# A change to a kernel

A Trainium2 kernel in raw Bass. Each change is traced through the code before it is run; then its result is given, and at the end why.

## The inputs

From the reference program:

~~~python
D_MODEL = 2048
BATCH = 1
SEQ = 256
DEPTH = 1
HEAD_DIM = 128
N_HEADS_FOX = 8
N_HEADS_DIL = 8
DIL_PATTERNS = ((128, 1), (512, 4), (2048, 16))
Q_BLOCK = 128
D_FF = 5632
CONV_WIDTH = 3
EPS = 1e-6
NEG_INF = -1e30
W_FOX = N_HEADS_FOX * HEAD_DIM
W_DIL = N_HEADS_DIL * HEAD_DIM
IN_SPLITS = (W_FOX, W_FOX, W_FOX, N_HEADS_FOX, W_DIL, W_DIL, W_DIL, D_MODEL, D_MODEL)
IN_COLS = sum(IN_SPLITS)
kernel_name = "hybrid_fox_dilated_convffn"
_drawn_inputs = setup_inputs
def setup_inputs(seed: int = 0) -> dict:
    key = jax.random.key(seed)
    ks = jax.random.split(key, 20)
    f32 = jnp.float32
    def nrm(k, shape, scale):
        return jax.random.normal(k, shape, f32) * scale
    return {
        "x": jax.random.normal(ks[0], (BATCH, SEQ, D_MODEL), f32),
        "g_attn": 1.0 + nrm(ks[1], (DEPTH, D_MODEL), 0.02),
        "w_in": nrm(ks[2], (DEPTH, D_MODEL, IN_COLS), D_MODEL ** -0.5),
        "b_forget": 3.0 + nrm(ks[3], (DEPTH, N_HEADS_FOX), 0.5),
        "g_q_fox": 1.0 + nrm(ks[4], (DEPTH, N_HEADS_FOX, HEAD_DIM), 0.02),
        "g_k_fox": 1.0 + nrm(ks[5], (DEPTH, N_HEADS_FOX, HEAD_DIM), 0.02),
        "g_q_dil": 1.0 + nrm(ks[6], (DEPTH, N_HEADS_DIL, HEAD_DIM), 0.02),
        "g_k_dil": 1.0 + nrm(ks[7], (DEPTH, N_HEADS_DIL, HEAD_DIM), 0.02),
        "w_br_fox": nrm(ks[8], (DEPTH, W_FOX, D_MODEL), W_FOX ** -0.5),
        "w_br_dil": nrm(ks[9], (DEPTH, W_DIL, D_MODEL), W_DIL ** -0.5),
        "w_out": nrm(ks[10], (DEPTH, D_MODEL, D_MODEL), D_MODEL ** -0.5),
        "g_ffn": 1.0 + nrm(ks[11], (DEPTH, D_MODEL), 0.02),
        "w_up": nrm(ks[12], (DEPTH, D_MODEL, 2 * D_FF), D_MODEL ** -0.5),
        "w_conv": nrm(ks[13], (DEPTH, CONV_WIDTH, 2 * D_FF), CONV_WIDTH ** -0.5),
        "b_conv": nrm(ks[14], (DEPTH, 2 * D_FF), 0.02),
        "w_down": nrm(ks[15], (DEPTH, D_FF, D_MODEL), D_FF ** -0.5),
    }
def setup_inputs(seed=0):
    import zlib
    import numpy as np
    out = dict(_drawn_inputs(seed))
    spreads = {}
    factors = {'g_attn': 6.108,
     'g_q_fox': 8.0,
     'g_k_fox': 8.0,
     'g_q_dil': 8.0,
     'g_k_dil': 8.0,
     'g_ffn': 3.962,
     'b_conv': 3.969}
    for name, (base, spread) in spreads.items():
        noise = np.random.default_rng([zlib.crc32(name.encode()), seed]).standard_normal(out[name].shape)
        drawn = base * np.exp(spread * noise) if base else spread * noise
        out[name] = __import__('jax').numpy.asarray(drawn.astype(out[name].dtype))
    for name, factor in factors.items():
        out[name] = (out[name] * factor).astype(out[name].dtype)
    return out
~~~

## The kernel

This version passes the check below. Parts that the changes do not touch are left out, as marked.

~~~python
import numpy as np
from contextlib import ExitStack
import concourse.bass as bass
from concourse import mybir
P = 128
SEQ = 256
RT = SEQ // P
DM = 2048
HD = 128
NHEADS = 16
D_FF = 5632
NB = 512
KU = 2
UNIT = KU * NB
UPR = 8
KT = DM // P
# ... lines 17 to 22 left out
BLOCKS = D_FF // NB
CT = NB // P
RING = 6
QU = 2
HK = KU * QU
GATE_UNIT = 24
PAIRS = 7
QK = 3
PLAIN = UPR - 2 * QU
LATE = 4
STEPS = ("P3", "P1", "P7", "P6", "P5", "P2", "P4")
QX = 2 * QU
# ... lines 35 to 42 left out
def uses_before(i, q):
    return (PAIRS + 1 if q < QU else 0) + i - first_block(q)
def added_before(i, q):
    before = 2 * PAIRS + 2 if q < QU else 0
    return before + sum(1 if fourth_by_transfer(b, q) else 2 for b in range(first_block(q), i))
def by_transfer_before(i, q):
    return sum(fourth_by_transfer(b, q) for b in range(first_block(q), i))
def fourth_by_transfer(i, q):
    return i < FULL or i >= WHOLE and q in (0, QX - 1)
# ... lines 52 to 58 left out
    units = []
# ... lines 60 to 75 left out
OUT_UNIT = BR_UNIT + 4 * UPR
def out_units():
# ... lines 78 to 83 left out
    units = third(0) + product("P3") + third(1) + product("P1") + third(2) + product("P7") + product("P6")
    units += plain(0, 0) + product("P5") + plain(0, 1) + plain(1, 0) + product("P2") + plain(0, 2)
    return units + product("P4") + plain(0, 3) + plain(1, 1, 2, 3) + third(*range(3, UPR))
OUTS = out_units()
# ... lines 88 to 90 left out
FF_UNIT = OUT_UNIT + len(OUTS)
GATE_PARTS = ("P3", "P5", "P6")
# ... lines 93 to 104 left out
        unit = GATES[n - GATE_UNIT]
    elif OUT_UNIT <= n < FF_UNIT:
        unit = OUTS[n - OUT_UNIT]
# ... lines 108 to 126 left out
HEAD_UNITS = [(0, 0), (1, 0), (0, 1), (1, 1)] + [(R, u) for R in range(3) for u in range(UPR) if u > 1 or R == 2]
HEAD_AT = {unit: n for n, unit in enumerate(HEAD_UNITS)}
# ... lines 129 to 134 stand in the diff
        def down(u):
            block = i - 1 if u < LATE else i - 2
            if block < 0 or (i == BLOCKS - 1 and u == LATE - 1):
                return []
            return [("D", block, u)]
        def product(name, of=i):
            return [("S", of, name, q) for q in range(quarters(of))]
# ... lines 142 to 158 left out
        if i >= WHOLE:
            units += product("P3") + down(4) + product("P1") + product("P7") + down(5) + product("P6") + down(6)
            units += down(7) + product("P5") + down(0) + down(1) + product("P2")
            units += product("P4") + down(2) if i == BLOCKS - 1 else down(2) + product("P4") + down(3)
            continue
        units += product("P3") + some("P1", 0) + down(4) + some("P1", 1, 2) + some("P7", 0, 1) + down(5)
        units += some("P7", 2)
        units += product("P6") + down(6) + product("P5") + down(7) + plain(1, 0, 1) + down(0) + down(1)
# ... lines 167 to 178 stand in the diff
SHIFTED = (14, 15)
def seeded(i):
    return 0 <= i < BLOCKS - 2
def seeds_before(i, c):
# ... lines 183 to 188 stand in the diff
    before = raw_use(FF_UNIT - 1)[1] if slot_of(k) < RAW_SLOTS else 0
    return before + sum(slot_of(m) == slot_of(k) for m in range(k + 1))
LAST_OWN = ("P5", "P6", "P3", "P1")
LAST_STEPS = ("P3", "P1", "P6", "P5", "P7")
LAST_AT = {name: len(STEPS) + n + 1 for n, name in enumerate(LAST_STEPS)}
PART_AT = {name: n + 1 for n, name in enumerate(STEPS)}
# ... lines 195 to 198 left out
S_GATT = S_ID + P
S_GFFN = S_GATT + KT
# ... lines 201 to 203 left out
S_WC = S_SEL + 8
# ... lines 205 to 215 left out
def decoder_layer(nc, x, x_t, smalls, consts, w_in, w_fox, w_dil, w_out, w_up, w_down, decay_dram, out):
# ... lines 217 to 224 left out
    out_rows = out.rearrange("b (r p) n -> p (b r) n", p=P)
# ... lines 226 to 228 left out
    with ctx:
# ... lines 230 to 236 left out
        w_hi = sb("w_hi", [P, RING, KU, NB], f32r)
        w_lo = sb("w_lo", [P, RING, KU, NB], f32r)
# ... lines 239 to 245 left out
        work = sb("work", [P, 8192])
        odd = sb("odd", [P, 3072])
        tmp = sb("tmp", [P, RT, NB])
# ... lines 249 to 252 left out
        wf = sb("wf", [P, 2 * SEQ], f32r)
        st = sb("st", [P, 96])
        acc = ctx.enter_context(nc.psum_tensor("acc", [P, 8, 512], f32))
        bank = [acc[:, i, :] for i in range(8)]
# ... lines 257 to 263 left out
        xr = work[:, 4096:8192].rearrange("p (r n) -> p r n", r=RT)
# ... lines 265 to 280 left out
        silu = work[:, 1024:2048].rearrange("p (j s) -> p j s", j=CT)
# ... lines 282 to 294 left out
        def gate_part(name, kt, parts):
            if name in GATE_PARTS:
                part = parts[:, GATE_PARTS.index(name), kt, :]
                return part[:, 0:P], part[:, P:2 * P]
            if name in ("P1", "P7"):
                part = own[:, ("P1", "P7").index(name), kt, :]
# ... lines 301 to 318 left out
        own_more = own_parts[:, :].rearrange("p (b k s) -> p b k s", b=4, s=2 * P)
        def last_of(name, k):
            if name in LAST_OWN:
                part = own_more[:, LAST_OWN.index(name), k, :]
                return part[:, 0:P], part[:, P:2 * P]
            kt, r = {"P7": (12, 1), "P2": (14, 0), "P4": (14, 1)}[name]
            return actB[:, kt + k, r * P:r * P + P], actB[:, kt + k, SEQ + r * P:SEQ + r * P + P]
        def last_half(name, half):
# ... lines 327 to 332 stand in the diff
            return odd[:, m * HK * P:(m + 1) * HK * P].rearrange("p (k s) -> p k s", k=HK)
        decay_all = work[:, 4096:6144].rearrange("p (h s) -> p h s", s=SEQ)
        decay = work[0:8, 3072:3072 + SEQ]
        key_squares = work[:, 7168:8192].rearrange("p (r n) -> p r n", r=RT)
        key_rows = work[:, 3072:4096].rearrange("p (r n) -> p r n", r=RT)
# ... lines 338 to 365 left out
        x_at = [raw_x[:, q, :] for q in range(QU)] + [raw_at[6], raw_at[4]]
# ... lines 367 to 381 left out
        smalls_in, consts_in, wf_in, x_again, out_done = (
            sem("smalls_in"), sem("consts_in"), sem("wf_in"), sem("x_again"), sem("out_done"))
# ... lines 384 to 387 left out
        x_loaded = [sem(f"x_loaded{q}") for q in range(QX)]
        y_loaded = [sem(f"y_loaded{q}") for q in range(QX)]
        x_summed = [sem(f"x_summed{q}") for q in range(QX)]
        y_summed = [sem(f"y_summed{q}") for q in range(QX)]
        hi_done, lo_done, used = sem("hi_done"), sem("lo_done"), sem("unit_used")
# ... lines 393 to 411 left out
        y_added = [sem(f"y_added{q}") for q in range(QX)]
        p1_copied, v_copied, u0_copied, u1_copied = sem("p1_copied"), sem("v_copied"), sem("u0_copied"), sem("u1_copied")
        c11_done, c12_done, c21_done, c22_done = sem("c11_done"), sem("c12_done"), sem("c21_done"), sem("c22_done")
        gate_ready, val_ready, tap2, conv_done, silu_done = (
            sem("gate_ready"), sem("val_ready"), sem("tap2"), sem("conv_done"), sem("silu_done"))
        up_scaled = sem("up_scaled")
        h_made, h_part_hi, h_part_lo = sem("h_made"), sem("h_part_hi"), sem("h_part_lo")
        g_p1, g_v, g_u0, g_u1 = sem("g_p1"), sem("g_v"), sem("g_u0"), sem("g_u1")
        g_c11, g_c12, g_c21, g_c22 = sem("g_c11"), sem("g_c12"), sem("g_c21"), sem("g_c22")
        g_v7, g_sig, kept_hi, kept_lo = (
            sem("g_v7"), sem("g_sig"), sem("kept_hi"), sem("kept_lo"))
        a_ready, a_hi, a_lo, d_added = sem("a_ready"), sem("a_hi"), sem("a_lo"), sem("d_added")
        d_seeded = sem("d_seeded")
# ... lines 425 to 434 left out
        def _(sp):
# ... lines 436 to 468 left out
            def load_gate_b11(c, q):
                to = raw_x[:, q, :].rearrange("p (k n) -> p k n", k=KU)
                sp.dma_start(to, pair_tile(0, c, q)).then_inc(x_loaded[q], 16)
            def load_gate_b21(c, q):
                to = raw_x[:, q, :].rearrange("p (k n) -> p k n", k=KU)
                sp.dma_start(to, pair_tile(0, c, QU + q)).then_inc(x_loaded[q], 16)
# ... lines 475 to 479 left out
            def load_b11(i, q):
                sp.dma_start(x_at[q], up_tile(0, i, first_pair(q))).then_inc(x_loaded[q], 16)
            def load_b21(i, q):
                sp.dma_start(x_at[q], up_tile(0, i, second_pair(q))).then_inc(x_loaded[q], 16)
            def load_b22(i, q):
                sp.dma_start(y_at[q], up_tile(1, i, second_pair(q))).then_inc(y_loaded[q], 16)
            def load_unit(unit):
                s = slot_of(LOAD_AT[unit])
                to = raw_at[s]
                if unit[0] == "U":
# ... lines 490 to 495 stand in the diff
                    to = to.rearrange("p (k n) -> p k n", k=KU)
                sp.dma_start(to, src).then_inc(w_loaded[s], 16)
            for u in range(UPR):
# ... lines 499 to 513 left out
            sp.dma_start(xr[:, 0, :], x_rows[:, 0, :]).then_inc(x_in[0], 16)
            for u in range(2, UPR):
                load(1, u, 1024)
                if u == 3:
                    sp.dma_start(xr[:, 1, :], x_rows[:, 1, :]).then_inc(x_in[1], 16)
# ... lines 519 to 558 left out
            def load_out(k):
                unit = OUT_LOADS[k]
                if unit[0] == "G":
                    _, c, side, j = unit
                    src = pair_tile(side, c, 2 * QU + j)
                else:
                    src = pair_tile(2, PAIRS, unit[1])
                s = raw_use(OUT_AT[unit])[0]
                sp.dma_start(raw[:, s, :].rearrange("p (k n) -> p k n", k=KU), src).then_inc(w_loaded[s], 16)
            for k in range(RAW_SLOTS):
                sp.wait_ge(lo_done, OUT_UNIT - RAW_SLOTS + k)
                load_out(k)
            for n, unit in enumerate(OUTS, OUT_UNIT):
                if unit[0] != "H":
                    k = OUT_LOAD_AT[unit] + RAW_SLOTS
                    if k < len(OUT_LOADS):
                        sp.wait_ge(lo_done, n)
# ... lines 576 to 578 left out
                if name == "P5":
                    sp.wait_ge(lo_done, n)
                    load_gate_b21(c, q)
                elif name == "P2":
                    sp.wait_ge(y_added[q], 2 * c + 2)
                    load_b11(0, q)
                elif name == "P4":
                    sp.wait_ge(lo_done, n)
                    load_b22(0, q)
            sp.wait_ge(o_lo, NHEADS)
            for k in range(2):
                load_unit(LOADS[k])
# ... lines 591 to 597 stand in the diff
                        sp.wait_ge(lo_done, n)
                        load_unit(LOADS[k])
                    continue
                _, i, name, q = unit
                if unit == ("S", 1, "P6", 0):
                    sp.wait_ge(lo_done, n)
                    for k in SHIFTED:
                        load_unit(LOADS[next_in_slot(k)])
                if name == "P5":
                    sp.wait_ge(lo_done, n)
                    load_b21(i, q)
                elif name == "P2" and i + 1 < BLOCKS:
                    if fourth_by_transfer(i, q):
                        sp.wait_ge(lo_done, n)
                    else:
                        sp.wait_ge(y_added[q], added_before(i, q) + 2)
                    load_b11(i + 1, q)
                    if i == FULL - 1 and q == QU - 1:
                        sp.wait_ge(part_lo, len(STEPS))
                        load_b11(FULL, QU)
# ... lines 618 to 623 stand in the diff
                    if i == FULL - 1 and q == QU - 1:
                        sp.wait_ge(more_lo, len(STEPS))
                        load_b22(FULL, QU)
# ... lines 627 to 637 stand in the diff
            def rows_unit(n, act, kts, banks, first, last, row0=None, onto_seed=False):
                pe.wait_ge(lo_done, n)
                s = n % RING
                for r in range(RT):
                    for k, kt in enumerate(kts):
                        a_h = act[:, kt, r * P:(r + 1) * P]
                        a_l = act[:, kt, SEQ + r * P:SEQ + (r + 1) * P]
                        o = banks[r][:, :]
                        nc.tensor.matmul(o, lhsT=a_h, rhs=w_hi[:, s, k, :], start=first and k == 0, stop=False,
                                         skip_group_check=onto_seed)
                        nc.tensor.matmul(o, lhsT=a_h, rhs=w_lo[:, s, k, :], start=False, stop=False,
                                         skip_group_check=onto_seed)
                        mm = nc.tensor.matmul(o, lhsT=a_l, rhs=w_hi[:, s, k, :], start=False,
                                              stop=last and k == KU - 1, skip_group_check=onto_seed)
                    if row0 is not None and r == 0:
                        mm.then_inc(row0, 1)
                mm.then_inc(used, 1)
            def plain_unit(n, act, kts, o0, o1, u0_wait, rows=(0, 1)):
                pe.wait_ge(lo_done, n)
                s = n % RING
                for r in rows:
# ... lines 659 to 661 left out
                    for k, kt in enumerate(kts):
                        a_h = act[:, kt, r * P:(r + 1) * P]
                        a_l = act[:, kt, SEQ + r * P:SEQ + (r + 1) * P]
                        nc.tensor.matmul(o, lhsT=a_h, rhs=w_hi[:, s, k, :], start=False, stop=False,
                                         skip_group_check=True)
                        nc.tensor.matmul(o, lhsT=a_h, rhs=w_lo[:, s, k, :], start=False, stop=False,
                                         skip_group_check=True)
                        mm = nc.tensor.matmul(o, lhsT=a_l, rhs=w_hi[:, s, k, :], start=False,
# ... lines 670 to 672 left out
            def product_unit(n, name, q, o, first, last):
                pe.wait_ge(lo_done, n)
                s = n % RING
                for k in range(KU):
                    if q == QX - 1:
                        a_h, a_l = last_of(name, k)
                    else:
                        part = part_of(name)[:, KU * q + k, :] if q < QU else more_of(name)[:, k, :]
                        a_h, a_l = part[:, 0:P], part[:, P:2 * P]
                    nc.tensor.matmul(o, lhsT=a_h, rhs=w_hi[:, s, k, :], start=first and k == 0, stop=False,
                                     skip_group_check=True)
                    nc.tensor.matmul(o, lhsT=a_h, rhs=w_lo[:, s, k, :], start=False, stop=False,
                                     skip_group_check=True)
# ... lines 686 to 1016 left out
            def product(n, i, name, q):
                if q == 0:
# ... lines 1019 to 1028 left out
                    elif name == "P6":
                        pe.wait_ge(p1_copied, i + 1)
                    elif name == "P5":
                        pe.wait_ge(v_copied, i + 1)
                    elif name == "P2":
                        pe.wait_ge(p1_copied, i + 1)
# ... lines 1035 to 1044 left out
            def plain_up(n, i, side, j, rows=(0, 1)):
                if i == 0 and side == 1 and j % 2 == 0:
                    pe.wait_ge(plain_lo, j // 2 + 1)
                kt = KU * (2 * quarters(i) + j)
                o0, o1 = (bank[1], bank[0]) if side else (bank[2], bank[3])
                act = actA if kt < 3 * CT else actB
# ... lines 1051 to 1057 stand in the diff
                if u == 0:
                    pe.wait_ge(a_lo, i + 1)
                if u % 2 == 0:
                    if i == BLOCKS - 2 and c == 2:
                        pe.wait_ge(c12_done, BLOCKS)
# ... lines 1063 to 1081 stand in the diff
                        turn_val(BLOCKS - 1)
                    elif unit[2] == LATE and unit[1] < BLOCKS - 2:
                        turn_val(unit[1] + 1)
                    continue
                if unit[0] == "U":
# ... lines 1087 to 1112 left out
        def _(act):
            def high(n):
                if n >= UNITS:
                    return
                if pair_product(n):
                    _, c, name, q = pair_product(n)
                    src = raw_x[:, q, :] if name in ("P1", "P5", "P2") else raw_y[:, q, :]
                    if name == "P1":
                        act.wait_ge(x_loaded[q], 16 * (2 * c + 1))
                    elif name == "P5":
                        act.wait_ge(x_summed[q], 16 * (c + 1))
                    elif name == "P2":
                        act.wait_ge(x_loaded[q], 16 * (2 * c + 2))
# ... lines 1126 to 1129 left out
                    elif name == "P6":
                        act.wait_ge(y_added[q], 2 * c + 1)
                    else:
                        act.wait_ge(y_added[q], 2 * c + 2)
                elif n < FF_UNIT:
# ... lines 1135 to 1144 stand in the diff
                    blocks = uses_before(i, q)
                    y_sums = blocks + by_transfer_before(i, q)
                    if name == "P1":
                        act.wait_ge(x_loaded[q], 16 * (2 * blocks + 1))
                    elif name == "P5":
                        act.wait_ge(x_summed[q], 16 * (blocks + 1))
                    elif name == "P2":
                        act.wait_ge(x_loaded[q], 16 * (2 * blocks + 2))
# ... lines 1153 to 1156 left out
                    elif name == "P6":
                        act.wait_ge(y_added[q], added_before(i, q) + 1)
                    elif not fourth_by_transfer(i, q):
                        act.wait_ge(y_added[q], added_before(i, q) + 2)
                    else:
                        act.wait_ge(y_summed[q], 16 * (y_sums + 2))
                if n >= RING:
                    act.wait_ge(used, n - RING + 1)
# ... lines 1165 to 1532 left out
            def running_sum(n, unit):
# ... lines 1534 to 1558 left out
                elif unit == ("U", i, 0, plain_units(i) - 1):
# ... lines 1560 to 1562 left out
                    nc.scalar.activation(val[0], bank[2][:, :], ACT.Copy, scale=xrs2[:, 0:1]).then_inc(c11_done, 1)
                elif unit == ("U", i, 1, plain_units(i) - 1):
# ... lines 1565 to 1567 left out
                    nc.scalar.activation(gate[1], bank[0][:, :], ACT.Copy, scale=xrs2[:, 1:2]).then_inc(u1_copied, 1)
            def seed_down(i, c):
# ... lines 1570 to 1572 left out
                else:
                    act.wait_ge(d_added, 8 * i + 2 * c)
                nc.scalar.activation(acc[:, 5:7, :], xr[:, :, c * NB:(c + 1) * NB], ACT.Copy).then_inc(d_seeded, 1)
            def down_out(n, unit):
                kind, i = unit[0], unit[1]
                if kind != "D" or unit[2] % 2 == 0:
                    return
                c = unit[2] // 2
                if seeded(i):
                    act.wait_ge(used, n + 1)
                    nc.scalar.activation(xr[:, :, c * NB:(c + 1) * NB], acc[:, 5:7, :], ACT.Copy).then_inc(d_added, RT)
# ... lines 1584 to 1592 stand in the diff
                    x2t_copy(3, bank[4:6])
                    plain_high(3)
                elif unit == ("S", 1, "P7", 1):
                    newest_tap(0, 1)
                elif unit == ("S", 1, "P5", QU - 1):
                    hidden_high(0)
                if unit == ("S", 1, "P6", 1):
                    high(n - 1 + RING)
                if unit != ("S", 1, "P6", 0):
                    high(n + RING)
                if unit == ("S", 0, "P5", QU - 1):
                    x2_squares(3)
# ... lines 1605 to 1610 stand in the diff
                    elif unit == ("D", BLOCKS - 2, LATE):
                        hidden_high(BLOCKS - 1)
                    elif unit[2] == 6 and unit[1] < BLOCKS - 2:
# ... lines 1614 to 1664 left out
        def _(dve):
            def low(n):
                if n >= UNITS:
                    return
                pair = pair_product(n)
                if pair:
                    _, c, name, q = pair
# ... lines 1672 to 1691 stand in the diff
                dve.wait_ge(scores, h + 1)
                parts = ((0, P), (P, 3 * P))
                if dil:
                    nc.vector.tensor_tensor(prob[:, :], bank[4][:, 0:3 * P], bias[:, :], ALU.add).then_inc(biased, 1)
                    dve.wait_ge(biased, h - 7)
                for i, (a, b) in enumerate(parts):
                    if dil:
                        t = nc.vector.reduce_max(mx[:, i:i + 1], prob[:, a:b], AX.X)
                    else:
                        t = nc.vector.tensor_tensor_reduce(out=prob[:, a:b], in0=bank[4][:, a:b], in1=bias[:, a:b],
                                                           scale=1.0, scalar=-3.0e38, op0=ALU.add, op1=ALU.max,
# ... lines 1703 to 1705 left out
                nc.vector.tensor_scalar(nmx, mx, -1.0, None, ALU.mult).then_inc(maxed, 1)
                dve.wait_ge(exped, h + 1)
                if dil:
                    for i, (a, b) in enumerate(parts):
                        t = nc.vector.tensor_tensor_reduce(out=prob[:, a:b], in0=prob[:, a:b], in1=count[:, a:b],
                                                           scale=1.0, scalar=0.0, op0=ALU.mult, op1=ALU.add,
# ... lines 1712 to 1731 left out
            def scaled_low(dst_src, kt, bank_half, gains, done):
                dst, src = dst_src
# ... lines 1734 to 1736 left out
            def part_low(name):
                dve.wait_ge(part_hi, PART_AT[name])
                hi, lo, part = part_of(name)[:, :, 0:P].bitcast(f32), part_of(name)[:, :, P:2 * P], fp32_part[name]
# ... lines 1740 to 2088 left out
            def x2_norm():
                dve.wait_ge(x2_sq, 8)
                nc.vector.tensor_reduce(out=xss, in_=ssp.rearrange("p (r c) -> p r c", r=RT), axis=AX.X,
                                        op=ALU.add).then_inc(sums_x, 1)
                dve.wait_ge(sums_x, 3)
                nc.vector.tensor_scalar(xms, xss, 1.0 / DM, EPS, ALU.mult, ALU.add).then_inc(ms_x, 1)
            def older_tap(i, side, tap):
# ... lines 2096 to 2107 left out
                t.then_inc(tap1 if tap else conv_done, 1)
            def hidden(i):
                dve.wait_ge(silu_done, i + 1)
                dve.wait_ge(conv_done, 2 * i + 2)
                nc.vector.tensor_tensor(silu, conv, silu, ALU.mult).then_inc(a_ready, 1)
            def hidden_low(i):
                dve.wait_ge(a_hi, i + 1)
                nc.vector.tensor_tensor(hidden_of(i)[:, :, SEQ:2 * SEQ], silu, hidden_of(i)[:, :, 0:SEQ].bitcast(f32),
# ... lines 2116 to 2125 stand in the diff
                    dve.wait_ge(used, n + 1)
                for r in range(RT):
                    if row0 and r == 1:
                        dve.wait_ge(used, n + 1)
                    part = xr[:, r, c * NB:(c + 1) * NB]
                    nc.vector.tensor_tensor(part, down_banks(i, c)[r][:, :], part, ALU.add).then_inc(d_added, 1)
# ... lines 2132 to 2134 left out
            def empty_banks(n, unit):
                kind, i = unit[0], unit[1]
                if kind == "D" and unit[2] % 2 == 1:
                    if not seeded(i):
                        add_down(n, i, unit[2] // 2)
                    if unit[2] == 1 and FULL <= i + 1 < BLOCKS:
                        dve.wait_ge(u1_copied, i + 2)
                        result(bank[3][:, :], nrs2[:, 1:2], gate[1], c22_done)
                elif unit == ("D", i, 0) and WHOLE <= i + 1 < BLOCKS:
                    dve.wait_ge(u0_copied, i + 2)
                    result(bank[1][:, :], xrs2[:, 0:1], gate[0], c12_done)
                elif unit == ("S", i, "P4", QX - 1) and i >= WHOLE:
                    dve.wait_ge(used, n + 1)
                    dve.wait_ge(v_copied, i + 1)
                    result(bank[3][:, :], xrs2[:, 1:2], val[1], c21_done)
                elif unit == ("D", i, 0) and 0 < i + 1 < FULL:
                    dve.wait_ge(u1_copied, i + 2)
                    result(bank[3][:, :], nrs2[:, 1:2], gate[1], c22_done)
                elif unit == ("U", i, 1, plain_units(i) - 1):
                    dve.wait_ge(used, n + 1)
                    dve.wait_ge(u0_copied, i + 1)
                    dve.wait_ge(up_scaled, 1)
                    result(bank[1][:, :], xrs2[:, 0:1], gate[0], c12_done)
                    if i == 0:
                        dve.wait_ge(u1_copied, 1)
                        dve.wait_ge(nrs_ready, 1)
                        result(bank[3][:, :], nrs2[:, 1:2], gate[1], c22_done)
                elif unit == ("U", 0, 0, 2) or unit == ("U", i, 0, plain_units(i) - 1) and i:
                    dve.wait_ge(used, AT["U", i, 0, plain_units(i) - 1] + 1)
                    dve.wait_ge(v_copied, i + 1)
                    dve.wait_ge(up_scaled, 2)
# ... lines 2166 to 2178 stand in the diff
                        older_tap(BLOCKS - 1, 1, 1)
                        older_tap(BLOCKS - 1, 1, 0)
                        hidden(BLOCKS - 1)
                    elif i == BLOCKS - 2 and u == LATE:
# ... lines 2183 to 2240 left out
        def _(pool):
# ... lines 2242 to 2310 left out
            def add_tile(side, i, kt_pair, to, done):
                nc.gpsimd.dma_start(to, w_up[1 - side, i, kt_pair, :, :], accum_op=ALU.add).then_inc(done, 16)
            for n, unit in enumerate(FFN, FF_UNIT):
# ... lines 2314 to 2316 left out
                if name == "P3":
                    pool.wait_ge(lo_done, n)
                    add_tile(1, i, first_pair(q), y_at[q], y_summed[q])
                elif name == "P7":
                    pool.wait_ge(y_added[q], added_before(i, q) + 1)
                    add_tile(1, i, first_pair(q), x_at[q], x_summed[q])
                elif name == "P6" and fourth_by_transfer(i, q):
                    pool.wait_ge(lo_done, n)
                    add_tile(0, i, second_pair(q), y_at[q], y_summed[q])
# ... lines 2326 to 2331 stand in the diff
    c[:, C_U:C_U + P] = i <= s
    c[:, C_M:C_M + P] = 1.0
    for n, d in enumerate((i - s, i - s + P, i - s)):
        at = slice(n * P, (n + 1) * P)
# ... lines 2336 to 2340 left out
def kernel(x, g_attn, w_in, b_forget, g_q_fox, g_k_fox, g_q_dil, g_k_dil, w_br_fox, w_br_dil, w_out, g_ffn,
# ... lines 2342 to 2344 left out
    def tiles(v):
# ... lines 2346 to 2359 left out
    up = np.ascontiguousarray(np.asarray(w_up)[0].reshape(UPR, KU, P, 2, BLOCKS, NB).transpose(3, 4, 0, 2, 1, 5))
    up = up.reshape(2, BLOCKS, UPR, P, UNIT)
# ... lines 2362 to 2374 left out
~~~

## The check

Each version is built for the chip and then run in the instruction-level simulator with its race detector on. The run must end, and the outputs must be finite and agree with the reference within bounds. A version can fail by a data race, a semaphore race, a deadlock, NaN or inf, wrong values, a read of memory that it has not written, or a refusal by the build. The simulator fills memory that was never written with NaN and refuses most reads of bytes that still belong to an earlier tile. The race detector takes semaphore waits and drains, with what follows from them, as order. Queue order serves between TensorE's matmuls and transposes, except in the row-tile case below; on another engine it does not order a compute instruction's write after an earlier compute instruction's read, whatever the distance. It also counts as data races, when nothing orders them, two engines on one PSUM bank and 32-partition quadrant, reads included; two matmuls from different row tiles of one tiling mode into one bank and quadrant; and two Pool instructions in which different Q7 cores both read or both write the same 16 partitions, the cores being counted from each operand's start partition. A wait on an engine's compute instruction covers its earlier compute instructions. Most reads of SBUF or PSUM bytes last written under another tensor's name are refused, padding included.

## Change 1, to the kernel above

~~~diff
--- before.py
+++ after.py
@@ -129,6 +129,13 @@
 ROUND_BANKS = ((2, 3), (0, 1), (2, 3))
 PAIR_LOADS_AT = {14: (1, 0), 17: (1, 1), 20: (0, 0), 23: (0, 1)}
 OUT_BANKS = {"P3": 3, "P1": 0, "P7": 2, "P6": 0, "P5": 0, "P2": 1, "P4": 2}
+TAIL_STEPS = ("P1", "P7", "P6", "P5", "P2", "P4", "P3")
+TAIL_BANKS = {"P1": 4, "P6": 4, "P5": 4, "P7": 7, "P4": 7, "P2": 2, "P3": 5}
+TAIL_TILE = {"P1": 4, "P2": 5, "P3": 7}
+TAIL_SUMS = {"P4": (0, (7, 6, 4, 5)), "P6": (1, (7, 6, 4)), "P7": (2, (7, 6)), "P5": (3, (4, 6))}
+TAIL_PARTS = ("P1", "P7", "P6", "P5", "P3")
+TAIL_MADE = {"P5": 13, "P6": 14, "P7": 15, "P3": 16}
+TAIL_STORES = ((0, 0), (1, 0), (1, 3), (0, 2), (1, 2), (0, 3), (0, 1), (1, 1))
 def ffn_units():
     units = []
     for i in range(BLOCKS):
@@ -167,12 +174,14 @@
         units += some("P2", 0, 1) + some("P4", 0, 1) + some("P2", 2) + some("P4", 2)
         units += plain(0, 0) + down(2) + plain(0, 1) + down(3)
     units += [("D", BLOCKS - 2, u) for u in range(LATE - 1, UPR)]
-    units += [("D", BLOCKS - 1, u) for u in range(UPR)]
+    units += [("D", BLOCKS - 1, u) for u in range(2)]
+    units += [("T", BLOCKS - 1, name) for name in TAIL_STEPS]
+    units += [("D", BLOCKS - 1, u) for u in range(2, LATE)]
     return units
 FFN = ffn_units()
 AT = {unit: FF_UNIT + m for m, unit in enumerate(FFN)}
 UNITS = FF_UNIT + len(FFN)
-LOADS = [unit for unit in FFN if unit[0] != "S"]
+LOADS = [unit for unit in FFN if unit[0] in ("U", "D", "O") or unit[0] == "T" and unit[2] in TAIL_TILE]
 LOAD_AT = {unit: m for m, unit in enumerate(LOADS)}
 FIRST_SLOTS = (8, 9, 0, 1, 2, 3)
 SLOTS = 10
@@ -183,6 +192,10 @@
     return 4 * i + c
 def slot_of(k):
     return FIRST_SLOTS[k % len(FIRST_SLOTS)]
+def tail_sum_loads(q):
+    return 2 * uses_before(BLOCKS, q) + 1
+def tail_sum_adds(q):
+    return uses_before(BLOCKS, q) + next(len(tiles) - 1 for at, tiles in TAIL_SUMS.values() if at == q)
 def next_in_slot(k):
     return next((m for m in range(k + 1, len(LOADS)) if slot_of(m) == slot_of(k)), len(LOADS))
 def load_count(k):
@@ -327,6 +340,15 @@
             if name in LAST_OWN:
                 return own_more[:, LAST_OWN.index(name), :, half * P:half * P + P]
             return actB[:, 12:14, half * SEQ + P:half * SEQ + 2 * P]
+        def tail_part(name):
+            if name == "P7":
+                return wf[:, :].rearrange("p (k s) -> p k s", k=KU)
+            return own_more[:, LAST_OWN.index(name), :, :]
+        t11, t21 = silu[:, 0:2, 0:P], silu[:, 0:2, P:SEQ]
+        t12, t22 = silu[:, 2:4, 0:P], silu[:, 2:4, P:SEQ]
+        def tail_sum(m):
+            return work[:, m * KU * P:(m + 1) * KU * P].rearrange("p (k s) -> p k s", k=KU)
+        fp32_tail = {"P1": t11, "P5": tail_sum(0), "P6": tail_sum(1), "P7": tail_sum(2), "P3": tail_sum(3)}
         def hidden_of(i):
             return actA[:, 2 * CT:3 * CT, :] if i % 2 else actA[:, 3 * CT:4 * CT, :]
         def sum_at(m):
@@ -490,6 +512,8 @@
                     src = up_tile(unit[2], unit[1], 2 * quarters(unit[1]) + unit[3])
                 elif unit[0] == "D":
                     src = w_down[unit[1], unit[2], :, :]
+                elif unit[0] == "T":
+                    src = w_down[unit[1], TAIL_TILE[unit[2]], :, :]
                 else:
                     _, c, u = unit
                     src = w_out_v[:, KU * u:KU * u + KU, NB * c:NB * c + NB]
@@ -591,7 +615,12 @@
             for k in range(RAW_SLOTS):
                 sp.wait_ge(lo_done, FF_UNIT - RAW_SLOTS + k)
                 load_unit(LOADS[2 + k])
+            def load_tail_base(q):
+                base = next(tiles[0] for at, tiles in TAIL_SUMS.values() if at == q)
+                sp.dma_start(x_at[q], w_down[BLOCKS - 1, base, :, :]).then_inc(x_loaded[q], 16)
             for n, unit in enumerate(FFN, FF_UNIT):
+                if unit[0] == "T" and unit[2] not in TAIL_TILE:
+                    continue
                 if unit[0] != "S":
                     k = next_in_slot(LOAD_AT[unit])
                     if k < len(LOADS) and LOAD_AT[unit] not in SHIFTED:
@@ -618,6 +647,12 @@
                     elif i == WHOLE - 1 and q == QX - 2:
                         sp.wait_ge(more_lo, LAST_AT["P5"])
                         load_b11(WHOLE, QX - 1)
+                elif name == "P2":
+                    if fourth_by_transfer(i, q):
+                        sp.wait_ge(lo_done, n)
+                    else:
+                        sp.wait_ge(y_added[q], added_before(i, q) + 2)
+                    load_tail_base(q)
                 elif name == "P4" and i + 1 < BLOCKS:
                     sp.wait_ge(lo_done, n)
                     load_b22(i + 1, q)
@@ -627,11 +662,10 @@
                     elif i == WHOLE - 1 and q == QX - 2:
                         sp.wait_ge(more_lo, LAST_AT["P5"])
                         load_b22(WHOLE, QX - 1)
-            for c in range(4):
-                for r in range(RT):
-                    sp.wait_ge(d_added, 8 * (BLOCKS - 1) + 2 * c + r + 1)
-                    sp.dma_start(out_rows[:, r, c * NB:(c + 1) * NB], xr[:, r, c * NB:(c + 1) * NB])\
-                        .then_inc(out_done, 16)
+            for m, (r, c) in enumerate(TAIL_STORES):
+                sp.wait_ge(d_added, 8 * (BLOCKS - 1) + m + 1)
+                sp.dma_start(out_rows[:, r, c * NB:(c + 1) * NB], xr[:, r, c * NB:(c + 1) * NB])\
+                    .then_inc(out_done, 16)
             sp.wait_ge(out_done, 16 * 4 * RT)
         @block.tensor
         def _(pe):
@@ -1051,7 +1085,7 @@
                 plain_unit(n, act, (kt, kt + 1), o0[:, :], o1[:, :], i + 1 if side and j == 0 else 0, rows)
             def down_pair(i, c):
                 at = 4 * (i - BLOCKS + 2) + c
-                pairs = {2: (0, 1), 3: (2, 3), 4: (5, 6), 5: (0, 1), 6: (2, 3), 7: (4, 7)}.get(at, (5, 6))
+                pairs = {2: (0, 1), 3: (2, 3), 4: (5, 6), 5: (0, 1)}.get(at, (5, 6))
                 return bank[pairs[0]], bank[pairs[1]]
             def down_unit(n, i, u):
                 c = u // 2
@@ -1063,19 +1097,52 @@
                         pe.wait_ge(u1_copied, BLOCKS)
                     elif i == BLOCKS - 2 and c == 3:
                         pe.wait_ge(c21_done, BLOCKS)
-                    elif i == BLOCKS - 1 and c < 3:
+                    elif i == BLOCKS - 1:
                         pe.wait_ge(d_added, 8 * i - 4 + 2 * c)
-                    elif i == BLOCKS - 1:
-                        pe.wait_ge(conv_done, 2 * BLOCKS)
                     elif seeded(i):
                         pe.wait_ge(d_seeded, seeds_before(i, c) + 1)
                     elif i or c:
                         pe.wait_ge(d_added, 8 * i + 2 * c)
-                last = i == BLOCKS - 1 and u == UPR - 1
+                last = n == UNITS - 1
                 k = KU * (u % 2)
                 rows_unit(n, hidden_of(i), (k, k + 1), down_pair(i, c), u % 2 == 0 and not seeded(i), u % 2 == 1,
                           row0_done if last else None, seeded(i))
+            def tail_product(n, name):
+                if name == "P1":
+                    pe.wait_ge(conv_done, 2 * BLOCKS)
+                elif name == "P6" or name == "P2":
+                    pe.wait_ge(p1_copied, BLOCKS + 1)
+                elif name == "P5":
+                    pe.wait_ge(g_v, PAIRS + 2)
+                elif name == "P4":
+                    pe.wait_ge(g_v7, PAIRS + 2)
+                elif name == "P3":
+                    pe.wait_ge(d_seeded, seeds_before(BLOCKS - 2, 0) + 1)
+                if name in TAIL_PARTS:
+                    pe.wait_ge(h_part_lo, 8 + TAIL_PARTS.index(name) + 1)
+                pe.wait_ge(lo_done, n)
+                o = bank[TAIL_BANKS[name]]
+                s = n % RING
+                for k in range(KU):
+                    if name in TAIL_PARTS:
+                        part = tail_part(name)[:, k, :]
+                        a_h, a_l = part[:, 0:P], part[:, P:2 * P]
+                    else:
+                        kt, at = KU + k, P if name == "P4" else 0
+                        a_h = hidden_of(BLOCKS - 1)[:, kt, at:at + P]
+                        a_l = hidden_of(BLOCKS - 1)[:, kt, SEQ + at:SEQ + at + P]
+                    first = name in ("P1", "P7") and k == 0
+                    nc.tensor.matmul(o, lhsT=a_h, rhs=w_hi[:, s, k, :], start=first, stop=False,
+                                     skip_group_check=True)
+                    nc.tensor.matmul(o, lhsT=a_h, rhs=w_lo[:, s, k, :], start=False, stop=False,
+                                     skip_group_check=True)
+                    mm = nc.tensor.matmul(o, lhsT=a_l, rhs=w_hi[:, s, k, :], start=False, stop=k == KU - 1,
+                                          skip_group_check=True)
+                mm.then_inc(used, 1)
             for n, unit in enumerate(FFN, FF_UNIT):
+                if unit[0] == "T":
+                    tail_product(n, unit[2])
+                    continue
                 if unit[0] == "D":
                     down_unit(n, unit[1], unit[2])
                     if unit == ("D", BLOCKS - 2, LATE - 1):
@@ -1135,10 +1202,14 @@
                     s, loads = raw_use(n)
                     src = raw[:, s, :]
                     act.wait_ge(w_loaded[s], 16 * loads)
-                elif FFN[n - FF_UNIT][0] != "S":
+                elif FFN[n - FF_UNIT] in LOAD_AT:
                     k = LOAD_AT[FFN[n - FF_UNIT]]
                     src = raw_at[slot_of(k)]
                     act.wait_ge(w_loaded[slot_of(k)], 16 * load_count(k))
+                elif FFN[n - FF_UNIT][0] == "T":
+                    q = TAIL_SUMS[FFN[n - FF_UNIT][2]][0]
+                    src = x_at[q]
+                    act.wait_ge(x_summed[q], 16 * tail_sum_adds(q))
                 else:
                     _, i, name, q = FFN[n - FF_UNIT]
                     src = (x_at if name in ("P1", "P5", "P2") else y_at)[q]
@@ -1584,9 +1655,30 @@
                 following = (i, c + 1) if c < 3 else (i + 1, 0)
                 if seeded(following[0]):
                     seed_down(*following)
+            def tail_high(name):
+                if name == "P1":
+                    act.wait_ge(a_ready, BLOCKS)
+                else:
+                    act.wait_ge(h_made, TAIL_MADE[name])
+                nc.scalar.activation(tail_part(name)[:, :, 0:P], fp32_tail[name], ACT.Copy,
+                                     scale=-1.0 if name == "P1" else 1.0).then_inc(h_part_hi, 1)
+            def tail_copy(n, name):
+                act.wait_ge(used, n + 1)
+                if name == "P1":
+                    act.wait_ge(d_added, 8 * (BLOCKS - 1))
+                    nc.scalar.activation(bank[2], bank[4], ACT.Copy, scale=-1.0).then_inc(p1_copied, 1)
+                elif name == "P7":
+                    nc.scalar.activation(tmp[:, 1, :], bank[7], ACT.Copy).then_inc(g_v7, 1)
+                elif name == "P5":
+                    act.wait_ge(d_seeded, seeds_before(BLOCKS - 2, 0) + 1)
+                    nc.scalar.activation(xr[:, 0, 3 * NB:], bank[4], ACT.Copy).then_inc(g_u0, 1)
+                else:
+                    nc.scalar.activation(tmp[:, 0, :], bank[4], ACT.Copy, scale=-1.0).then_inc(g_v, 1)
             for n, unit in enumerate(FFN, FF_UNIT):
                 running_sum(n, unit)
                 down_out(n, unit)
+                if unit[0] == "T" and unit[2] in ("P1", "P7", "P6", "P5"):
+                    tail_copy(n, unit[2])
                 if unit == ("U", 1, 1, 0):
                     seed_down(0, 0)
                 if unit == ("S", 0, "P5", QU - 1):
@@ -1605,6 +1697,14 @@
                 elif unit == ("U", 0, 1, 0):
                     act.wait_ge(warm, 2)
                     nc.scalar.activation(st[:, 91:92], st[:, 90:91], ACT.Silu)
+                if unit == ("T", BLOCKS - 1, "P6"):
+                    act.wait_ge(d_added, 8 * (BLOCKS - 1) + 2)
+                    nc.scalar.activation(bank[5], xr[:, 0, 3 * NB:], ACT.Copy).then_inc(d_seeded, 1)
+                elif unit == ("D", BLOCKS - 2, UPR - 2):
+                    for part in TAIL_PARTS:
+                        tail_high(part)
+                if unit[0] == "T":
+                    continue
                 if unit[0] == "D":
                     if unit == ("D", BLOCKS - 2, LATE - 1):
                         newest_tap(BLOCKS - 1, 1)
@@ -1672,20 +1772,21 @@
                     src = raw_x[:, q, :] if name in ("P1", "P5", "P2") else raw_y[:, q, :]
                 elif n < FF_UNIT:
                     src = raw[:, raw_use(n)[0], :]
-                elif FFN[n - FF_UNIT][0] != "S":
+                elif FFN[n - FF_UNIT] in LOAD_AT:
                     src = raw_at[slot_of(LOAD_AT[FFN[n - FF_UNIT]])]
+                elif FFN[n - FF_UNIT][0] == "T":
+                    src = x_at[TAIL_SUMS[FFN[n - FF_UNIT][2]][0]]
                 else:
                     _, i, name, q = FFN[n - FF_UNIT]
                     src = (x_at if name in ("P1", "P5", "P2") else y_at)[q]
                 dve.wait_ge(hi_done, n)
                 nc.vector.tensor_tensor(w_lo[:, n % RING, :, :], src.rearrange("p (k n) -> p k n", k=KU),
                                         w_hi[:, n % RING, :, :].bitcast(f32), ALU.subtract).then_inc(lo_done, 1)
-                if (pair and name == "P2"
-                        or n >= FF_UNIT and FFN[n - FF_UNIT][2] == "P2" and not fourth_by_transfer(i, q)):
+                up = n >= FF_UNIT and FFN[n - FF_UNIT][0] == "S"
+                if pair and name == "P2" or up and name == "P2" and not fourth_by_transfer(i, q):
                     dve.wait_ge(lo_done, n)
                     nc.vector.tensor_tensor(y_at[q], y_at[q], x_at[q], ALU.add).then_inc(y_added[q], 1)
-                elif (n >= FF_UNIT and FFN[n - FF_UNIT][2] == "P7"
-                      or pair and name == "P7"):
+                elif (pair or up) and name == "P7":
                     dve.wait_ge(lo_done, n)
                     nc.vector.tensor_tensor(y_at[q], y_at[q], x_at[q], ALU.add).then_inc(y_added[q], 1)
             def softmax_head(h, bias, dil):
@@ -2116,10 +2217,10 @@
                                         ALU.subtract).then_inc(a_lo, 1)
             def down_banks(i, c):
                 at = 4 * (i - BLOCKS + 2) + c
-                pairs = {2: (0, 1), 3: (2, 3), 4: (5, 6), 5: (0, 1), 6: (2, 3), 7: (4, 7)}.get(at, (5, 6))
+                pairs = {2: (0, 1), 3: (2, 3), 4: (5, 6), 5: (0, 1)}.get(at, (5, 6))
                 return bank[pairs[0]], bank[pairs[1]]
             def add_down(n, i, c):
-                row0 = i == BLOCKS - 1 and c == 3
+                row0 = n == UNITS - 1
                 if row0:
                     dve.wait_ge(row0_done, 1)
                 else:
@@ -2166,13 +2267,72 @@
                     result(bank[3][:, :], xrs2[:, 1:2], val[1], c21_done)
                 elif unit == ("O", 3, UPR - 1):
                     add_x2(n, 3, bank[6:8])
+            def make_tail():
+                n1, n2, s3, n4 = (fp32_tail[name] for name in ("P5", "P6", "P7", "P3"))
+                dve.wait_ge(a_ready, BLOCKS)
+                nc.vector.tensor_tensor(n1, t21, t22, ALU.subtract).then_inc(h_made, 1)
+                dve.wait_ge(h_made, TAIL_MADE["P5"])
+                nc.vector.tensor_tensor(n2, t11, n1, ALU.subtract).then_inc(h_made, 1)
+                nc.vector.tensor_tensor(s3, t11, t21, ALU.subtract).then_inc(h_made, 1)
+                dve.wait_ge(h_made, TAIL_MADE["P7"])
+                nc.vector.tensor_tensor(n4, t12, n2, ALU.subtract).then_inc(h_made, 1)
+            def tail_low(name):
+                dve.wait_ge(h_part_hi, 12 + TAIL_PARTS.index(name) + 1)
+                part = tail_part(name)
+                hi, lo = part[:, :, 0:P].bitcast(f32), part[:, :, P:2 * P]
+                if name == "P1":
+                    nc.vector.scalar_tensor_tensor(out=lo, in0=fp32_tail[name], scalar=-1.0, in1=hi, op0=ALU.mult,
+                                                   op1=ALU.subtract).then_inc(h_part_lo, 1)
+                else:
+                    nc.vector.tensor_tensor(lo, fp32_tail[name], hi, ALU.subtract).then_inc(h_part_lo, 1)
+            def tail_rows(r, side):
+                return xr[:, r, (2 + side) * NB:(3 + side) * NB]
+            def tail_sums(n, name):
+                if name == "P7":
+                    dve.wait_ge(g_v7, PAIRS + 2)
+                    dve.wait_ge(d_added, 8 * (BLOCKS - 1))
+                    nc.vector.tensor_tensor(tail_rows(1, 1), tail_rows(1, 1), tmp[:, 1, :], ALU.subtract)\
+                        .then_inc(g_u1, 1)
+                elif name == "P6":
+                    dve.wait_ge(g_v, PAIRS + 2)
+                    nc.vector.tensor_tensor(tail_rows(1, 0), tail_rows(1, 0), tmp[:, 0, :], ALU.add).then_inc(g_c21, 1)
+                elif name == "P5":
+                    dve.wait_ge(g_u0, PAIRS + 2)
+                    dve.wait_ge(g_u1, PAIRS + 2)
+                    nc.vector.tensor_tensor(tail_rows(1, 1), bank[4], tail_rows(1, 1), ALU.add).then_inc(d_added, 1)
+                elif name == "P2":
+                    dve.wait_ge(used, n + 1)
+                    nc.vector.tensor_tensor(tail_rows(0, 0), bank[2], tail_rows(0, 0), ALU.add).then_inc(d_added, 1)
+                elif name == "P4":
+                    dve.wait_ge(used, n + 1)
+                    dve.wait_ge(g_c21, PAIRS + 2)
+                    nc.vector.tensor_tensor(tail_rows(1, 0), bank[7], tail_rows(1, 0), ALU.add).then_inc(d_added, 1)
+                elif name == "P3":
+                    dve.wait_ge(used, n + 1)
+                    dve.wait_ge(g_u0, PAIRS + 2)
+                    nc.vector.tensor_tensor(tail_rows(0, 1), bank[5], tail_rows(0, 1), ALU.add).then_inc(d_added, 1)
             for n, unit in enumerate(FFN, FF_UNIT):
-                empty_banks(n, unit)
+                last_adds = unit[0] == "D" and unit[1] == BLOCKS - 1
+                if not last_adds:
+                    empty_banks(n, unit)
                 if unit == ("S", 0, "P5", QU - 1):
                     plain_low(3)
                 elif unit == ("S", 1, "P5", QU - 1):
                     hidden_low(0)
                 low(n + RING)
+                if unit == ("D", BLOCKS - 2, UPR - 2):
+                    make_tail()
+                elif unit == ("D", BLOCKS - 2, UPR - 1):
+                    for part in ("P1", "P7", "P6"):
+                        tail_low(part)
+                elif unit == ("D", BLOCKS - 1, 0):
+                    for part in ("P5", "P3"):
+                        tail_low(part)
+                if last_adds:
+                    empty_banks(n, unit)
+                if unit[0] == "T":
+                    tail_sums(n, unit[2])
+                    continue
                 if unit[0] == "D":
                     _, i, u = unit
                     if i == BLOCKS - 2 and u == LATE - 1:
@@ -2326,6 +2486,16 @@
                     if i == 0 and q == QU - 1:
                         pool.wait_ge(ms_x, 2)
                         nc.gpsimd.tensor_tensor(xrs2, xms, mhalf[:, 0:2], ALU.pow).then_inc(rs_x, 1)
+            for more in range(3):
+                for q, tiles in TAIL_SUMS.values():
+                    if more + 1 >= len(tiles):
+                        continue
+                    if more:
+                        pool.wait_ge(x_summed[q], 16 * (uses_before(BLOCKS, q) + more))
+                    else:
+                        pool.wait_ge(x_loaded[q], 16 * tail_sum_loads(q))
+                    nc.gpsimd.dma_start(x_at[q], w_down[BLOCKS - 1, tiles[more + 1], :, :], accum_op=ALU.add)\
+                        .then_inc(x_summed[q], 16)
 def _constants():
     c = np.zeros((P, C_N), np.float32)
     i, s = np.arange(P)[:, None], np.arange(P)[None, :]
~~~

### Trace

1. The diff, hunk by hunk.
 - Constants: the `TAIL_*` tables name tail products, banks 4, 7, 2, 5, and tiles of `w_down[10]`.
 - `ffn_units`: `D 10,4..7` go away. Seven `T` units stand between `D 10,1` and `D 10,2`. `LOADS` takes only T units with a tile (P1, P2, P3).
 - Helpers: `tail_sum_loads` and `tail_sum_adds` count `x_loaded` and `x_summed`.
 - Views: `tail_part` (`own_parts`, `wf`), `t11..t22` (`silu`), `tail_sum` (`work` 0:1024).
 - sp: the T tile load, `load_tail_base` into `x_at[q]`, and the store order by `d_added`.
 - pe: `down_pair`, `down_unit` and `tail_product`.
 - act: `high` sources, `tail_high`, `tail_copy` and a seed of bank 5.
 - dve: `low` sources and its y-add conditions, `row0`, `make_tail`, `tail_low`, `tail_sums`, and later adds for block 10.
 - pool: chained accumulating DMAs into `x_at`.

2. Algebra. Unit u means column block u//2 and K half u%2, so tiles 4, 5, 6, 7 are b11, b21, b12, b22. All sums are plain ADDs although Winograd needs differences; is a sign lost? With D = diag(1,-1), take A~ = AD and B~ = DBD. Then S1 = t21-t22 = n1, S2 = -n2, S3 = t11-t21 = s3, S4 = -n4. T1 = -(4+6), T2 = 7+6+4, T3 = 7+6, T4 = 7+6+4+5. These are the lists of `TAIL_SUMS`, with the bases as first entries.

3. Bank sums. P1 uses -t11, so bank 4 = -P1. The copy with `scale=-1.0` puts P1 in bank 2, and P2 adds t12·b21 = C11. P6 with n2 makes bank 4 = -U2; the copy into `tmp[:, 0, :]` negates it to U2. P7 starts bank 7; P4 adds t22·T4; U2 + bank 7 = C21. P5 makes bank 4 = -(U2+P5); minus `tmp[:, 1, :]` (P7) it is C22. Bank 5 holds xr plus n4·b22, and xr(0,3) is overwritten by bank 4; their sum is xr + C12. P2 and P4 read `hidden_of(10)` at kt 2 and 3, row 0 or row 1, which are t12 and t22. The signs are right.

4. Accumulation onto engine-written data: P2, P3 have `first` False. The Trainium skill on PSUM says that ACT writes leave the has_written bits alone, and a matmul adds where the bit is set. Bank 2 was last written over 512 columns by `D 9,6..7`, and bank 5 by `D 10,0..1`, so the bits are set and the seed is added to. Banks 4 and 7 open with start on P1, P7 at k 0.

5. Unit order from `D 9,3`, as a0: D9,3..7 are a0..a4, D10,0..1 a5,a6, P1 a7, P7 a8, P6 a9, P5 a10, P2 a11, P4 a12, P3 a13, D10,2..3 a14,a15. `down_pair`: (9,2) banks 0,1; (9,3) banks 2,3; (10,0) banks 5,6; (10,1) banks 0,1. PE waits `d_added` 76 for (10,0), which covers (9,1) on 5,6, and 78 for (10,1), which covers (9,2) on 0,1. Both close.

6. Bank conflicts. Bank 4 at P1 is guarded by `conv_done, 2 * BLOCKS`, the wait that guarded banks 4 and 7 before. ACT copies bank 4 to bank 2 after `used` and `d_added` 80, so DVE's adds from banks 2,3 are over. P6 and P2 wait `p1_copied` 12. P5 waits `g_v` 9 for the P6 copy; P4 waits `g_v7` 9 for the P7 copy. ACT seeds bank 5 after `d_added` 82, and PE P3 waits `d_seeded` 37 (4·9+1; blocks 0..8 give 36). DVE reads bank 4 only after `g_u0`, which ACT's read of it raises. No pair overlaps.

7. `d_added` and stores. DVE raises 81,82 at D10,1, then P5 gives 83 (1,3), P2 84 (0,2), P4 85 (1,2), P3 86 (0,3), D10,3 87 and 88 (0,1),(1,1). `TAIL_STORES` has this very order with `8 * (BLOCKS - 1) + m + 1`. Every increment there is DVE's, so no wait can be met by another one.

8. xr hazards. P5 reads what P7 wrote: waits `g_u1`. P4 reads what P6 wrote: waits `g_c21`. P3 reads what ACT wrote: waits `g_u0`. ACT overwrites xr(0,3) after its own seed read, with the `d_seeded` wait in between. Each is closed by its own line.

9. Part buffers. ACT writes `own_parts` at a3; block 10's P5, q 3 still read it on PE? `high(n + RING)` just before waits `used` n+1, so PE has finished D9,6. DVE writes the low half after `h_part_hi`. `wf`'s width of 512 fits k=2, s=256.
 `make_tail` writes `work` 0:1024; `silu` starts at 1024 and `xr` at 4096. If the conv result lies in 0:1024 (its view is left out), DVE's `a_ready` 11 wait follows the read in `hidden`. n2 waits for n1 (13), n4 for 15, which covers n2. ACT reads P7's sum at `h_made` 15, P6 at 14, P5 at 13, P3 at 16. These match the make order. P1's low part is -t11 - hi by `scalar_tensor_tensor`, right.

10. Base counts of `h_made` 12, `h_part_hi` 12, `h_part_lo` 8 and `g_*` 8 rest on lines left out. The 8 agrees with `PAIRS + 1` uses in `uses_before`; the 12s and the 8 of `h_part_lo` cannot be confirmed here.

11. Weight sums. `load_tail_base(q)` runs at block 10's P2, q 0..3. For q 0 and 3 (`fourth_by_transfer`) it waits `lo_done` n, for q 1 and 2 it waits the y add that reads x; so `x_at[q]` is free. `x_loaded` becomes 2·uses+1, as Pool waits. For q 0: uses = 8+11 = 19 if its first block is 0; Pool adds tile 6 after the load, tile 4 at `x_summed` 16·20, tile 5 at 16·21; ACT waits 16·22. For q 3, one add, waits +1. The skill's DMA page says accumulates on the same bytes must wait for the earlier one's semaphore; these do. Slots 4 and 6 (`x_at[3]`, `x_at[2]`) are not among `FIRST_SLOTS`.

12. Deadlock. ACT's high for P7 at a2 needs Pool's sums, which need only sp's loads at S units. ACT at a3 waits `h_made`; DVE makes these after low(a9), whose hi ACT issued just before. DVE's lows at a4 and a5 need only those highs. DVE at a8 takes low(a14), which needs ACT at a8 after P7's copy; PE's P7 needs `h_part_lo` 10, issued at a4. ACT's seed at a9 waits 82, issued by DVE at a6 before P1. PE P5 waits `g_v`, raised by ACT at a9. DVE P5 waits `g_u0`, raised by ACT at a10. No circle.

13. Remaining edits. `row0 = n == UNITS - 1` on DVE matches PE's `last`, both at D10,3, so `row0_done` rises once. The y-add condition now asks for kind `S`, so T units named P7 or P2 do not trigger it; `up` short-circuits before i, q matter. sp skips T units without a tile and chains the others through `next_in_slot`. `empty_banks` and `down_out` ignore kind T. The Pool loop's filter is left out; so is part of `running_sum`.

14. Weighing. No printed line shows a fault. The riskiest new access is ACT's overwrite of xr(0,3) with bank 4 while bank 5 holds the old rows; the `d_seeded` wait before the copy and `g_u0` before DVE's add close it. What is left is the unseen base counts of step 10. The forecast is a pass.

Verdict before the run: it passes the check (chance of passing: 79 in 100).

### Result

The version passed the check. It also gave the right result on a Trainium2 chip.

## Why change 1 passed

A near version failed with a data race:

~~~text
PsumBankConflict: PSUM bank conflict (core 0): DVE READ(acc) and the earlier Activation READ(acc) both use PSUM bank 4, partitions 0-31, and nothing orders them: the earlier instruction is Activation instruction #1180 and engine DVE is only synchronized with Activation instructions through #1178.
Prior Instruction I-11016 : ACT Activation wait:S[d_seeded]>=37 out=[dt.float32@work_set+5632:[[8192, 128], [1, 512]]] in=[dt.float32@acc_set+2048:[[4096, 128], [1, 512]], 0, 1, 0] func=ActivationFunctionType.Copy  update:S[g_u0]++1
[cut]
~~~

From that version to this one:

~~~diff
--- before.py
+++ after.py
@@ -2298,5 +2298,5 @@
                     nc.vector.tensor_tensor(tail_rows(1, 0), tail_rows(1, 0), tmp[:, 0, :], ALU.add).then_inc(g_c21, 1)
                 elif name == "P5":
-                    dve.wait_ge(used, n + 1)
+                    dve.wait_ge(g_u0, PAIRS + 2)
                     dve.wait_ge(g_u1, PAIRS + 2)
                     nc.vector.tensor_tensor(tail_rows(1, 1), bank[4], tail_rows(1, 1), ALU.add).then_inc(d_added, 1)
~~~

The likeliest place to break was bank 4 at the tail's P5. Two engines read it after the P5 matmuls: ACT copies it to `xr[:, 0, 3 * NB:]` and raises `g_u0`, while DVE adds it in `tail_rows(1, 1)`. `dve.wait_ge(g_u0, PAIRS + 2)` makes the DVE read wait for the ACT copy. It also orders DVE after PE, because ACT waits `used` n+1 before copying.

The near version had `dve.wait_ge(used, n + 1)` there instead. That wait covers the P5 matmuls on PE but not the ACT copy that follows them, and `g_u1` is DVE's own. The message matches: the ACT instruction reads `acc_set+2048`, which is 4·512 and so bank 4. It writes `work_set+5632`, which is 4096 + 3·512 and so the xr block (0,3), and updates `g_u0`. DVE was synchronized only through #1178, not #1180.

The deciding rule is that two engines on one bank and 32-partition quadrant must be ordered, even when both only read. The check's message applies it, and the Trainium skill on PSUM states it, with ScalarE-read against VectorE-read measured as a collision. This version also gave the right result on a chip; the near one there is not run.

The trace in hindsight. The forecast was right. Step 6 decided it: "DVE reads bank 4 only after `g_u0`, which ACT's read of it raises". That is the pair of the near version's message. Its `d_seeded` count of 37 (4·9+1) appears in the message too. 

Step 14 names the overwrite of xr(0,3) as riskiest, yet cites the same `g_u0` wait; the bank 4 read pair was the one that broke nearby. Step 10's bases of 12 and 8, step 9's conv view and step 11's first block rest on left-out lines; the pass settles that no harm came of them in the simulator.

To carry over. When a change gives one PSUM bank a second reader of the same sums on another engine, check that a wait or an explicit drain, or what follows from them, orders the later reader after the earlier read; a wait on the matmul that filled the bank does not order the two reads.
